# A change to a kernel

A Trainium2 kernel in raw Bass. Each change is traced through the code before it is run; then its result is given, and at the end why.

## The inputs

From the reference program:

~~~python
D_MODEL = 1024
BATCH = 1
SEQ = 512
DEPTH = 2
DA_HEADS = 4
DA_QK_DIM = 64
DA_V_DIM = 2 * DA_QK_DIM
DA_QK_WIDTH = DA_HEADS * 2 * DA_QK_DIM
DA_WIDTH = DA_HEADS * DA_V_DIM
ROPE_THETA = 500000.0
ROT_DIM = DA_QK_DIM // 4
Q_BLOCK = 128
HG_HEADS = 4
HG_K_DIM = 128
HG_V_DIM = 128
HG_K_WIDTH = HG_HEADS * HG_K_DIM
HG_V_WIDTH = HG_HEADS * HG_V_DIM
HG_CHUNK = 64
FFN_HIDDEN = -(-8 * D_MODEL // (3 * 256)) * 256
NORM_EPS = 1e-6
IN_SIZES = (DA_QK_WIDTH, DA_QK_WIDTH, DA_WIDTH,
            HG_K_WIDTH, HG_K_WIDTH, HG_K_WIDTH, HG_V_WIDTH, HG_V_WIDTH,
            D_MODEL, D_MODEL)
IN_WIDTH = sum(IN_SIZES)
DEPTH_2 = 1
N_Q_HEADS = 8
N_KV_HEADS = 2
HEAD_DIM = 64
Q_GROUP = N_Q_HEADS // N_KV_HEADS
ATTN_WIDTH = N_Q_HEADS * HEAD_DIM
KV_WIDTH = N_KV_HEADS * HEAD_DIM
WINDOW = 128
BLOCK = 128
N_BUCKETS = 32
MAX_DISTANCE = 128
NEG_INF = -1e30
SSM_WIDTH = D_MODEL // 2
SSM_GROUP = 16
SSM_GROUPS = SSM_WIDTH // SSM_GROUP
SSM_STATE = 64
DT_MIN = 1e-3
def setup_inputs(seed=0):
    out = dict(first_inputs(seed))
    for name, value in second_inputs(seed + 1).items():
        if name != "x":
            out[name + "_2"] = value
    return out
def setup_inputs(seed=0):
    import zlib
    import numpy as np
    out = dict(_drawn_inputs(seed))
    spreads = {}
    factors = {'da_norm': 3.727,
     'hg_norm': 6.02,
     'ffn_norm': 2.699,
     'sinks_2': 8.0,
     'lam_re_2': 64.0,
     'b_re_2': 3.062,
     'b_im_2': 3.071,
     'c_re_2': 3.086,
     'c_im_2': 3.091}
    for name, (base, spread) in spreads.items():
        noise = np.random.default_rng([zlib.crc32(name.encode()), seed]).standard_normal(out[name].shape)
        drawn = base * np.exp(spread * noise) if base else spread * noise
        out[name] = __import__('jax').numpy.asarray(drawn.astype(out[name].dtype))
    for name, factor in factors.items():
        out[name] = (out[name] * factor).astype(out[name].dtype)
    return out
~~~

## The kernel

This version passes the check below. Parts that the changes do not touch are left out, as marked.

~~~python
import math
from contextlib import ExitStack
import numpy as np
import concourse.bass as bass
from concourse import mybir
F32 = mybir.dt.float32
F32R = mybir.dt.float32r
I32 = mybir.dt.int32
U8 = mybir.dt.uint8
ALU = mybir.AluOpType
ACT = mybir.ActivationFunctionType
AX = mybir.AxisListType
ds = bass.ds
P = 128
D = 1024
S = 512
KD = D // P
TB = S // P
DEPTH = 2
HEADS = 4
BW = HEADS * P
FT = -(-8 * D // (3 * 256)) * 2
# ... lines 23 to 28 left out
U_BFF, U_BQ, U_BI, U_ATT, U_BG, U_GATES, U_WA, U_WB, U_WO, U_GU, U_DN, U_LAYER = (
    0, 2, 3, 4, 7, 8, 12, 13, 14, 16, 27, 33)
J_WA, J_WB, J_WO, J_GU, J_DN, J_LAYER = 12, 14, 16, 18, 29, 31
QH, KVH, HD = 8, 2, 64
D_FF = 4 * D
GROUPS, GC, NS = 32, 16, 64
PAIRS = GROUPS // 2
CT = 8
# ... lines 37 to 47 left out
R_ATTN, R_FFN, R_DA, R_HG, R_LB, R_FINAL, R_PRE2, R_POST2, R_MPRE2, R_MPOST2, R_ALL = (
    0, 16, 32, 40, 48, 64, 72, 80, 88, 96, 104)
L_ATTN, L_FFN, L_DA, L_HG, L_LB, L_OMLB, L_NLAM, L_ALL = 0, 8, 16, 20, 24, 32, 40, 41
KB = 1024
class Signal:
    def __init__(self, sem, per_layer=0, credit=0):
        self.sem, self.per, self.credit = sem, per_layer, credit
    def at(self, layer, k):
        return layer * self.per + (k + self.credit)
# ... lines 57 to 60 left out
def t5_bucket(d, buckets=32, most=128):
    exact = buckets // 2
    if d < exact:
# ... lines 64 to 70 stand in the diff
    def sb(name, shape, dt=F32):
        return ctx.enter_context(nc.sbuf_tensor(name, shape, dt))
    def sem(name, per_layer=0, credit=0):
        return Signal(ctx.enter_context(nc.semaphore(name)), per_layer, credit)
    xT = sb("xT", [P, KD, S])
    h_hi_at = nc.sbuf_base
    h_hi = sb("h_hi", [P, KD, S], F32R)
    h_lo_at = nc.sbuf_base
    h_lo = sb("h_lo", [P, KD, S], F32R)
# ... lines 80 to 83 left out
    ones = sb("ones", [P, 2])
    par = sb("par", [P, R_ALL])
    lay = sb("lay", [P, DEPTH, L_ALL])
    cur = sb("cur", [P, L_ALL])
# ... lines 88 to 93 left out
    small = sb("small", [P, 64])
# ... lines 95 to 103 left out
    def at(name, kb, shape, dt=F32):
        n = 4 * int(np.prod(shape[1:])) if dt != U8 else int(np.prod(shape[1:]))
# ... lines 106 to 111 stand in the diff
    pos_i = at("pos_i", 24, [P, TB], I32)
    pos_f = at("pos_f", 25, [P, TB])
# ... lines 114 to 126 left out
    ob = at("ob", 40, [P, HEADS, S])
# ... lines 128 to 135 left out
    oa = at("oa", 32, [P, HEADS, S])
    sq_b = at("sq_b", 0, [P, HEADS, S])
    sq_a = at("sq_a", 16, [P, HEADS, S])
# ... lines 139 to 142 left out
    o_hi = at("o_hi", 64, [P, 2 * HEADS, S], F32R)
    o_lo = at("o_lo", 80, [P, 2 * HEADS, S], F32R)
# ... lines 145 to 147 left out
    hid_hi = at("hid_hi", 0, [P, FT, S], F32R)
    hid_lo = at("hid_lo", 44, [P, FT, S], F32R)
# ... lines 150 to 161 left out
    bias = at("bias", 86.5, [P, QH, 2 * P])
# ... lines 163 to 198 left out
    HT2 = D_FF // P // 2
    hid2_hi = at("hid2_hi", 0, [P, HT2, S], F32R)
    hid2_lo = at("hid2_lo", 32, [P, HT2, S], F32R)
    y2 = at("y2", 64, [P, KD, S])
    r2 = at("r2", 80, [P, 2, S])
    hq2 = at("hq2", 84, [P, 2, S])
    x_out = at("x_out", 0, [P, TB, D])
# ... lines 206 to 212 stand in the diff
    lo_done = sem("lo_done", credit=2)
# ... lines 214 to 218 left out
    setup_pe = sem("setup_pe")
# ... lines 220 to 231 stand in the diff
    x_done = sem("x_done", 2 * KD, credit=KD)
# ... lines 233 to 262 left out
    f_sig = sem("f_sig", FT)
    f_mul = sem("f_mul", FT, credit=2)
    f_hid = sem("f_hid", FT)
    f_lod = sem("f_lod", FT)
    st_out = sem("st_out")
    block = ctx.enter_context(nc.Block())
    def w_src(m, s, src, eng):
# ... lines 270 to 272 left out
        for half in (slice(0, 64), slice(64, P)):
            eng.dma_start(dst[half], src[half]).then_inc(raw_in[s].sem, 16)
    def split_hi(act, m, s):
        act.wait_ge(raw_in[s].sem, m * 32 + 32)
        act.wait_ge(tick.sem, m * 4 + (2 * s + 2))
        act.copy(w_hi[:, s, :], raw[:, s, :]).then_inc(hi_done.sem, 1)
# ... lines 279 to 286 left out
    def bank_ready(pe, jm, b):
        pe.wait_ge(psum_free[b].sem, jm + 1)
    def pe_feature(pe, m, s, jm, b, x_hi, x_lo, k_wait=None):
        unit_ready(pe, m, s)
        bank_ready(pe, jm, b)
        wh = w_hi[:, s, :].rearrange("p (k c) -> p k c", k=KD)
        wl = w_lo[:, s, :].rearrange("p (k c) -> p k c", k=KD)
        for j in range(2):
            for k in range(KD):
                if k_wait is not None and j == 0:
                    k_wait(k)
                c = slice(j * P, (j + 1) * P)
                mm = triple(pe, psG[:, 2 * b + j, :], wh[:, k, c], wl[:, k, c], x_hi[:, k, :], x_lo[:, k, :],
                            k == 0, k == KD - 1)
            mm.then_inc(tick.sem, 1)
# ... lines 302 to 313 left out
    def pe_branch(pe, m, s, jm, x_hi, x_lo, k0):
# ... lines 315 to 317 left out
        for j in range(4):
            if j % 2 == 0:
                bank_ready(pe, jm, j // 2)
            for k in range(4):
                c = slice(j * P, (j + 1) * P)
                mm = triple(pe, psG[:, j, :], wh[:, k, c], wl[:, k, c], x_hi[:, k0 + k, :], x_lo[:, k0 + k, :],
# ... lines 324 to 372 stand in the diff
    def h_lo_t(k):
        return h_lo[:, k, :]
    T_ATTN, T_DA, T_FFN = 0, KD, KD + HEADS
    def halves(x, h):
        return x[:, :, :].rearrange("p a (n two i) -> p (a n) two i", two=2, i=h)
# ... lines 378 to 442 left out
    def far_pe(pe, layer, a):
# ... lines 444 to 448 left out
        for s in range(TB):
            k, q = (Kf, Qf) if s < 2 else (Kb, Qb)
            t0 = 2 * P if s < 2 else 0
# ... lines 452 to 534 left out
    def attention_act(act, layer):
        for it in range(STEPS + 1):
            if it < STEPS:
                if it >= 2:
                    act.wait_ge(w_done.sem, w_done.at(layer, it - 1))
                for c in range(2):
                    act.wait_ge(sc_max.sem, sc_max.at(layer, 2 * it + c + 1))
                    act.activation(prob[:, it % 2, c, :], psG[:, 2 * (it % 2) + c, :], ACT.Exp,
                                   bias=stat[:, it % 2, c:c + 1],
# ... lines 544 to 617 left out
        for r, src in rows:
# ... lines 619 to 636 left out
    def setup_dve(dve):
# ... lines 638 to 693 left out
        dve.drain()
# ... lines 695 to 701 stand in the diff
        act.wait_ge(setup.sem, 2)
        act.activation(small[:, 54:58], small[:, 50:54], ACT.Exp)
# ... lines 704 to 706 left out
    def layer_sync(sp, l):
# ... lines 708 to 725 left out
        with sp.Fori(0, 2) as i:
            for u in range(6):
                k0 = KD * (u % 3)
                rows = slice(k0 * P, min(k0 + KD, FT) * P)
                w_src(m + i * 3 + (U_DN + u // 2), u % 2, w("w_down", rows, ds(i * 512 + UC * (u // 3), UC)), sp)
    def layer_pe(pe, l):
# ... lines 732 to 738 stand in the diff
            level_pe(pe, l, lv)
            u = 6 + lv
            pe_token(pe, um + u // 2, u % 2, jm + u // 2, u % 2)
        mate_pe(pe, l)
# ... lines 743 to 752 stand in the diff
        pe.wait_ge(n_lo.sem, n_lo.at(l, T_DA + HEADS))
        for u in range(2):
            pe_branch(pe, um + U_WA, u, jm + (J_WA + u), o_hi, o_lo, 0)
        pe.wait_ge(g_lo.sem, g_lo.at(l, HEADS))
        for u in range(2):
            pe_branch(pe, um + U_WB, u, jm + (J_WB + u), o_hi, o_lo, HEADS)
        def merged_tile(k):
            pe.wait_ge(m_lod.sem, m_lod.at(l, k + 1))
# ... lines 761 to 793 stand in the diff
            for j in range(2):
                act.wait_ge(tick.sem, T(m, s, j))
                a = 2 * (u % 2) + j
                src = psG[:, 2 * s + j, :]
# ... lines 798 to 817 left out
        for a in range(HEADS):
            act.wait_ge(far_mm.sem, far_mm.at(l, a + 1))
            if a >= 2:
                act.wait_ge(av_mm.sem, av_mm.at(l, a - 1))
# ... lines 822 to 832 stand in the diff
            for j in range(2):
# ... lines 834 to 837 left out
        for a in range(HEADS):
            act.wait_ge(g_mul.sem, g_mul.at(l, a + 1))
            act.copy(o_hi[:, HEADS + a, :], ob[:, a, :]).then_inc(g_hi.sem, 1)
# ... lines 841 to 851 left out
        for u in range(4):
            split_hi(act, um + (U_WA + 1 + u // 2), u % 2)
            if u >= 2:
                for k in range(4 * (u - 2), 4 * (u - 2) + 4):
                    act.wait_ge(m_sum.sem, m_sum.at(l, k + 1))
# ... lines 857 to 864 stand in the diff
            for j in range(2):
# ... lines 866 to 868 left out
            split_hi(act, m + 1, 1)
            for j in range(2):
# ... lines 871 to 884 stand in the diff
                c = 4 * d + a
                lb, omlb = cur[:, L_LB + c:L_LB + c + 1], cur[:, L_OMLB + c:L_OMLB + c + 1]
                t = Tx[:, d, a * S:(a + 1) * S]
                dve.tensor_scalar(t, t, omlb, lb, ALU.mult, ALU.add)
# ... lines 889 to 897 left out
        level_update(dve, 2 * P)
# ... lines 899 to 912 stand in the diff
        for a in range(HEADS):
            dve.wait_ge(g_hi.sem, g_hi.at(l, a + 1))
            dve.tensor_tensor(o_lo[:, HEADS + a, :], ob[:, a, :], o_hi[:, HEADS + a, :].bitcast(F32),
                              ALU.subtract).then_inc(g_lo.sem, 1)
        dve.wait_ge(g_sig.sem, g_sig.at(l, 3))
        for u in range(2):
            for j in range(4):
                dve.wait_ge(tick.sem, T(um + U_WA, u, j // 2))
# ... lines 921 to 924 left out
        for u in range(2):
            for j in range(4):
                dve.wait_ge(tick.sem, T(um + U_WB, u, j // 2))
# ... lines 928 to 932 left out
            for t in range(4 * u, 4 * u + 4):
                dve.tensor_tensor(ga[:, t, :], ga[:, t, :], gb[:, t, :], ALU.add).then_inc(m_sum.sem, 1)
# ... lines 935 to 938 left out
        with dve.Fori(0, 2) as i:
            for s in range(2):
                for j in range(2):
                    dve.wait_ge(tick.sem, T(um + i + U_WO, s, j))
# ... lines 943 to 950 stand in the diff
            for j in range(2):
# ... lines 952 to 960 left out
            for j in range(2):
                dve.wait_ge(f_hid.sem, f_hid.at(l, 0) + i * 2 + (j + 1))
                dve.tensor_tensor(hid_lo[:, ds(i * 2 + j, 1), :].rearrange("p a t -> p (a t)"), ht[:, j, :],
                                  hid_hi[:, ds(i * 2 + j, 1), :].bitcast(F32).rearrange("p a t -> p (a t)"),
                                  ALU.subtract).then_inc(f_lod.sem, 1)
        with dve.Fori(0, 2) as i:
            for c in range(2):
                for j in range(2):
                    u = 3 * c + 2
                    dve.wait_ge(tick.sem, T(um + i * 3 + (U_DN + u // 2), u % 2, j))
# ... lines 971 to 977 stand in the diff
    (K_GLU, K_WA, K_WS, K_WO, K_FA, K_DA, K_FB, K_DB) = 13, 15, 19, 23, 27, 35, 39, 47
    def un(k):
        return step(UB, 0, k)
# ... lines 981 to 1006 left out
    y_ok = sem("y_ok")
    x2_ok = sem("x2_ok")
    f2_r, f2_q, f2_hid, f2_lod = sem("f2_r"), sem("f2_q", credit=2), sem("f2_hid"), sem("f2_lod")
    o_tr, o_cp = sem("o_tr"), sem("o_cp")
    def second_sync(sp):
# ... lines 1012 to 1014 left out
        sp.wait_ge(x_done.sem, x_done.at(DEPTH, 0))
        with nc.allow_non_contiguous_dma(reason="small parameter layouts"):
            sp.dma_start(s_lam[0:16, :], io["lam_re_2"].rearrange("o (q g) p -> (o q) (g p)", g=2)).then_inc(ld2.sem, 16)
            sp.dma_start(s_lam[16:32, :], io["lam_im_2"].rearrange("o (q g) p -> (o q) (g p)", g=2)).then_inc(ld2.sem, 16)
            sp.dma_start(s_rows[:, :], io["log_dt_2"].rearrange("o (q g) -> (o q) g", g=2)).then_inc(ld2.sem, 16)
# ... lines 1020 to 1023 left out
            for r, name in enumerate(("c_re_2", "c_im_2")):
                src = io[name].rearrange("o (t g) c p -> (o g c) t p", t=4)
                for dup in range(2):
                    sp.dma_start(c_tok[:, r, :, dup, :], src).then_inc(ld2.sem, 16)
            sp.dma_start(t5_rb[:, :], io["rel_bias_2"].rearrange("b h -> h b")).then_inc(ld2.sem, 16)
            sp.dma_start(sink[:, :], io["sinks_2"].rearrange("o h -> (o h)").partition_broadcast(P)).then_inc(ld2.sem, 16)
# ... lines 1030 to 1062 left out
        for half, vf, vd in ((0, V_FA, V_DA), (1, V_FB, V_DB)):
# ... lines 1064 to 1067 left out
            with sp.Fori(0, 4) as i:
                for s in range(2):
                    r0 = (half * HT2 + KD * s) * P
                    w_src(i + (UB + vd // 2), s, io["w_ff_out_2"][0, r0:r0 + D, ds(i * UC, UC)]
# ... lines 1072 to 1089 stand in the diff
        pool.affine_select(out=exch[:, :], in_=exch[:, :], compare_op=ALU.not_equal, fill=1.0, base=-(P - 1),
                           pattern=[[1, P]], channel_multiplier=1).then_inc(consts.sem, 1)
    def tables_dve(dve):
# ... lines 1093 to 1099 left out
        lo = 0
        while lo < P:
            b = t5_bucket(lo)
            hi = lo
# ... lines 1104 to 1107 left out
            lo = hi
# ... lines 1109 to 1176 left out
        for r in range(2):
            d.wait_ge(s2_pe.sem, 2 + r)
            for half in range(2):
                rows = slice(NS * half, NS * half + NS)
                src = psH[rows, 1 + r, :].rearrange("p (t g two c) -> p t g two c", t=4, two=2, c=GC)[:, :, :, half, :]
# ... lines 1182 to 1215 left out
    def rot_dve(dve):
# ... lines 1217 to 1234 left out
        for n in (1, 2, 4, 8, 16, 32):
# ... lines 1236 to 1246 left out
            tt(ro, ro, x, ALU.subtract)
            tt(io_, io_, y, ALU.add)
# ... lines 1249 to 1256 stand in the diff
            pe_feature(pe, *un(V_Q + k), *jn(V_Q + k), h_hi, h_lo, first_tile if k == 0 else None)
        m, s = un(V_KV)
        jm, b = jn(V_KV)
# ... lines 1260 to 1273 left out
        for v in range(2):
            m, s = un(V_U + v)
            jm, b = jn(V_U + v)
# ... lines 1277 to 1280 left out
            for t in range(4):
                for k in range(KD):
                    cut = "p (m i) -> p i m"
                    hh = h_hi[:, k, :].rearrange(cut, i=4)[:, t]
                    hl = h_lo[:, k, :].rearrange(cut, i=4)[:, t]
                    out = psG[:, 2 * b + t // 2, (t % 2) * UC:(t % 2 + 1) * UC]
                    mm = triple(pe, out, hh, hl, wh[:, k, :], wl[:, k, :], k == 0, k == KD - 1)
# ... lines 1288 to 1294 stand in the diff
                for r in range(2):
# ... lines 1296 to 1313 left out
        for n in range(9):
            if n < 8:
                blk_n, g = n // 2, n % 2
                rows = slice(HD * g, HD * g + HD)
                k0 = max(blk_n - 1, 0) * P
# ... lines 1319 to 1400 left out
        def merged_tile(k):
# ... lines 1402 to 1428 stand in the diff
                    mm = pe.transpose(psH[:, n % 4, k * P:(k + 1) * P], xT[:, 4 * h + k, t * P:(t + 1) * P],
                                      ident[:, :])
                mm.then_inc(o_tr.sem, 1)
    def pe_branch2(pe, k, j, x_hi, x_lo):
# ... lines 1433 to 1437 left out
        for t in range(nt):
            jm, b = jn(j + t // 2)
            if t % 2 == 0:
                bank_ready(pe, jm, b)
            for kk in range(4):
                c = slice(t * P, (t + 1) * P)
                mm = triple(pe, psG[:, 2 * b + t % 2, :], wh[:, kk, c], wl[:, kk, c], x_hi[:, kk, :], x_lo[:, kk, :],
                            kk == 0, kk == 3)
            if t % 2:
                mm.then_inc(tick.sem, 1)
# ... lines 1448 to 1457 stand in the diff
            for j in range(2):
                act.wait_ge(tick.sem, Tn(k, j))
                for i in range(2):
                    mm = act.copy(q2[HD * k:HD * k + HD, 2 * j + i, :], psG[HD * i:HD * i + HD, 2 * b + j, :])
# ... lines 1462 to 1468 left out
        act.copy(v2[:, :, :].rearrange("p t c -> p (t c)"), psG[:, 2 * b + 1, :]).then_inc(psum_free[b].sem, 1)
# ... lines 1470 to 1529 left out
        for f in range(4):
            act.wait_ge(z_tr.sem, f + 1)
            src = psH[:, f, :].rearrange("p (j c) -> p c j", j=CT)
            act.copy(z2[:, f, :].rearrange("p (c j) -> p c j", j=CT), src)
        act.drain()
        for f in range(4):
            act.activation(z_w[:, 0, f, :], z2[:, f, :], ACT.Square).then_inc(z_sq.sem, 1)
        for f in range(4):
            act.wait_ge(z_in.sem, f + 1)
            act.activation(z_w[:, 1, f, :], z_w[:, 0, f, :], ACT.Sigmoid, scale=GELU).then_inc(z_sg.sem, 1)
        for f in range(4):
            act.wait_ge(z_ok.sem, f + 1)
            act.copy(z_hi[:, f, :], z2[:, f, :]).then_inc(z_hid.sem, 1)
        for f in range(4):
            act.copy(o2_hi[:, f, :], q2[:, f, :]).then_inc(o2_hid.sem, 1)
# ... lines 1545 to 1551 left out
        for f in range(4):
            act.wait_ge(zz_ok.sem, f + 1)
            act.copy(zz_hi[:, f, :], z2[:, f, :]).then_inc(zz_hid.sem, 1)
        for k in range(2):
            split_next(act, V_WA + k)
        for k in range(2):
            split_next(act, V_WS + k)
            for t in range(4 * k, 4 * k + 4):
                act.wait_ge(m2_sum.sem, t + 1)
# ... lines 1561 to 1570 stand in the diff
                    m = i + (UB + vf // 2)
                    split_hi(act, m + 1, s)
                    b = step(0, kf % 2, s)[1]
                    for j in range(2):
                        t = 2 * s + j
                        act.wait_ge(f2_q.sem, i * 4 + (16 * half + t - 1 + f2_q.credit))
# ... lines 1577 to 1579 left out
                    for j in range(2):
                        t = 2 * s + j
                        act.wait_ge(f2_q.sem, i * 4 + (16 * half + t + 1 + f2_q.credit))
                        act.copy(hid2_hi[:, ds(i * 4 + t, 1), :].rearrange("p a t -> p (a t)"), hq2[:, j, :])\
# ... lines 1584 to 1603 stand in the diff
        dve.wait_ge(s2_act.sem, 3)
# ... lines 1605 to 1674 left out
        tt(him[:, :, :], him[:, :, :], s_tmp[:, 1], ALU.add).then_inc(h_ok.sem, 1)
# ... lines 1676 to 1683 left out
        for f in range(4):
            dve.wait_ge(z_hid.sem, f + 1)
            tt(z_lo[:, f, :], z2[:, f, :], z_hi[:, f, :].bitcast(F32), ALU.subtract).then_inc(z_lod.sem, 1)
        for f in range(4):
            dve.wait_ge(o2_hid.sem, f + 1)
            tt(o2_lo[:, f, :], q2[:, f, :], o2_hi[:, f, :].bitcast(F32), ALU.subtract).then_inc(o2_lod.sem, 1)
# ... lines 1690 to 1692 left out
        for f in range(4):
            dve.wait_ge(zz_hid.sem, f + 1)
            tt(zz_lo[:, f, :], z2[:, f, :], zz_hi[:, f, :].bitcast(F32), ALU.subtract).then_inc(zz_lod.sem, 1)
        dve.wait_ge(g2_sig.sem, 1)
        for k0, v0, gate in ((K_WA, V_WA, g2a), (K_WS, V_WS, g2b)):
            for u in range(2):
                for j in range(4):
# ... lines 1700 to 1702 left out
                    if j % 2:
                        mm.then_inc(psum_free[jn(k0 + 2 * u + j // 2)[1]].sem, 1)
# ... lines 1705 to 1707 left out
                for t in range(4 * u, 4 * u + 4):
                    tt(g2a[:, t, :], g2a[:, t, :], g2b[:, t, :], ALU.add).then_inc(m2_sum.sem, 1)
                for t in range(4 * u, 4 * u + 4):
                    dve.wait_ge(m2_hid.sem, t + 1)
                    tt(m2_lo[:, t, :], g2a[:, t, :], m2_hi[:, t, :].bitcast(F32), ALU.subtract).then_inc(m2_lod.sem, 1)
        for k in range(4):
            b = jn(K_WO + k)[1]
            for j in range(2):
# ... lines 1716 to 1725 stand in the diff
                    dve.drain()
                    for j in range(2):
                        t = 2 * s + j
                        dve.wait_ge(f2_r.sem, i * 4 + (16 * half + t + 1))
                        tt(hq2[:, j, :], r2[:, j, :], r2[:, j, :], ALU.mult).then_inc(f2_q.sem, 1)
                    for j in range(2):
                        t = 2 * s + j
                        dve.wait_ge(f2_hid.sem, i * 4 + (16 * half + t + 1))
                        tt(hid2_lo[:, ds(i * 4 + t, 1), :].rearrange("p a t -> p (a t)"), hq2[:, j, :],
                           hid2_hi[:, ds(i * 4 + t, 1), :].bitcast(F32).rearrange("p a t -> p (a t)"),
                           ALU.subtract).then_inc(f2_lod.sem, 1)
            for c in range(4):
                b = jn(kd + c)[1]
                for j in range(2):
                    dve.wait_ge(tick.sem, Tn(vd + 2 * c + 1, j))
                    y = y2[:, 2 * c + j, :]
                    if half == 0:
                        mm = dve.tensor_copy(y, psG[:, 2 * b + j, :])
# ... lines 1744 to 1760 stand in the diff
        with sp.Fori(0, DEPTH) as l:
# ... lines 1762 to 1764 left out
    def _(pool):
        setup_pool(pool)
        second_pool(pool)
        with pool.Fori(0, ALL_PAIRS) as m:
            for s in range(2):
                pool.wait_ge(hi_done.sem, m * 2 + (s + 1))
                pool.tensor_tensor(w_lo[:, s, :], raw[:, s, :], w_hi[:, s, :].bitcast(F32), ALU.subtract)\
                    .then_inc(lo_done.sem, 1)
    @block.scalar
    def _(act):
# ... lines 1775 to 1780 stand in the diff
    @block.vector
    def _(dve):
        setup_dve(dve)
        with dve.Fori(0, DEPTH) as l:
            layer_dve(dve, l)
        second_dve(dve)
# ... lines 1787 to 1792 stand in the diff
_INS = ["x", "positions", "w_in", "da_lambda", "da_norm", "hg_lb_logits", "hg_norm", "w_a", "w_b", "w_o", "attn_norm",
# ... lines 1794 to 1797 left out
def kernel(**inputs):
# ... lines 1799 to 1803 left out
    arrays, io = {}, {}
    for name in _INS:
        a = _np.ascontiguousarray(inputs[name])
        arrays[f"in_{name}_dram"] = a
        io[name] = nc.dram_tensor(f"in_{name}_dram", a.shape, _mybir.dt.from_np(a.dtype), kind="ExternalInput").ap()
    io["out"] = nc.dram_tensor("out_0_dram", (1, S, D), F32, kind="ExternalOutput").ap()
# ... lines 1810 to 1812 left out
~~~

## The check

Each version is built for the chip and then run in the instruction-level simulator with its race detector on. The run must end, and the outputs must be finite and agree with the reference within bounds. A version can fail by a data race, a semaphore race, a deadlock, NaN or inf, wrong values, a read of memory that it has not written, or a refusal by the build. The simulator fills memory that was never written with NaN and refuses most reads of bytes that still belong to an earlier tile.

## Change 1, to the kernel above

~~~diff
--- before.py
+++ after.py
@@ -64,7 +64,7 @@
         return d
     f = np.float32(np.log(np.float32(d) / np.float32(exact))) / np.float32(math.log(most / exact))
     return min(exact + int(np.float32(f) * np.float32(buckets - exact)), buckets - 1)
-def build_kernel(nc, io, stop_after=None):
+def build_kernel(nc, io):
     with ExitStack() as ctx:
         build_in(nc, io, ctx)
 def build_in(nc, io, ctx):
@@ -106,6 +106,7 @@
         assert kb * KB + n <= ARENA, name
         return nc.alloc_sbuf_tensor_at(name, shape, dt, offset=base + int(kb * KB))
     h_tmp = nc.alloc_sbuf_tensor_at("h_tmp", [P, KD, S], F32, offset=h_lo_at)
+    rms = at("rms", 104, [P, S])
     x_tok = at("x_tok", 0, [P, TB, D])
     par_rows = at("par_rows", 16, [R_ALL, P])
     lam_rows = at("lam_rows", 20, [P, DEPTH * 4, 64])
@@ -206,7 +207,7 @@
     t5_dram = nc.dram_tensor("t5_dram", (QH, 3 * P), F32, kind="Internal").ap()
     psG = ctx.enter_context(nc.psum_tensor("psG", [P, 4, S], F32))
     psH = ctx.enter_context(nc.psum_tensor("psH", [P, 4, S], F32))
-    NORMS = 4
+    DNORMS, HNORMS = 2, 2
     NT = 2 * KD + HEADS
     raw_in = [sem("raw_in0"), sem("raw_in1")]
     hi_done = sem("hi_done")
@@ -220,12 +221,8 @@
     setup_act = sem("setup_act")
     x_tr = sem("x_tr")
     x_cp = sem("x_cp")
-    x_cp2 = sem("x_cp2")
-    n_sq = sem("n_sq", NORMS)
-    n_ss = sem("n_ss", NORMS)
-    n_sd = sem("n_sd", NORMS)
-    n_rs = sem("n_rs", NORMS)
-    n_rb = sem("n_rb", NORMS)
+    n_sq, n_ss, n_sd, n_rs, n_rb = (sem(name, HNORMS) for name in ("n_sq", "n_ss", "n_sd", "n_rs", "n_rb"))
+    d_sq, d_ss, d_sd = sem("d_sq", DNORMS * 4), sem("d_ss", DNORMS), sem("d_sd", DNORMS)
     n_tmp = sem("n_tmp", NT)
     n_hi = sem("n_hi", NT)
     n_lo = sem("n_lo", NT)
@@ -324,49 +321,64 @@
                             k == 0, k == 3)
             if j % 2:
                 mm.then_inc(tick.sem, 1)
-    def norm_act(act, layer, i, t0, src, sq, groups, width, tmp=None, hi=None):
+    def square_pair(act, layer, i, pair, src):
+        two = slice(2 * pair, 2 * pair + 2)
+        act.activation(h_tmp[:, two, :], src[:, two, :], ACT.Square).then_inc(d_sq.sem, 1)
+    def sum_pair(pe, layer, i, pair):
+        pe.wait_ge(d_sq.sem, d_sq.at(layer, 4 * i + pair + 1))
+        for k in (2 * pair, 2 * pair + 1):
+            mm = pe.matmul(psH[:, 0, :], ones[:, 0:1].broadcast_to([P, P]), h_tmp[:, k, :],
+                           start=k == 0, stop=k == KD - 1)
+        if pair == 3:
+            mm.then_inc(d_ss.sem, 1)
+    def rms_act(act, layer, i):
+        act.wait_ge(d_ss.sem, d_ss.at(layer, i + 1))
+        act.activation(rms[:, :], psH[:, 0, :], ACT.Sqrt, scale=1.0 / D, bias=eps_ap).then_inc(d_sd.sem, 1)
+    def inverse_rms(dve, layer, i):
+        dve.wait_ge(d_sd.sem, d_sd.at(layer, i + 1))
+        dve.reciprocal(rms[:, :], rms[:, :])
+        dve.drain()
+    def split_act(act, layer, t0, tmp, hi, n):
+        for k in range(n):
+            act.wait_ge(n_tmp.sem, n_tmp.at(layer, t0 + k + 1))
+            act.copy(hi(k), tmp[:, k, :]).then_inc(n_hi.sem, 1)
+    def split_dve(dve, layer, t0, src, tmp, gain, scale, hi, lo, n):
+        for k in range(n + 1):
+            if k < n:
+                dve.scalar_tensor_tensor(out=tmp[:, k, :], in0=src[:, k, :], scalar=gain[:, k:k + 1],
+                                         in1=scale(k), op0=ALU.mult, op1=ALU.mult).then_inc(n_tmp.sem, 1)
+            if k > 0:
+                dve.wait_ge(n_hi.sem, n_hi.at(layer, t0 + k))
+                dve.tensor_tensor(lo(k - 1), tmp[:, k - 1, :], hi(k - 1).bitcast(F32), ALU.subtract)\
+                   .then_inc(n_lo.sem, 1)
+    def rms_split_dve(dve, layer, i, t0, gain):
+        inverse_rms(dve, layer, i)
+        split_dve(dve, layer, t0, xT, h_tmp, gain, lambda k: rms[:, :], h_hi_t, h_lo_t, KD)
+    def norm_act(act, layer, i, src, sq):
         act.activation(sq, src, ACT.Square).then_inc(n_sq.sem, 1)
         act.wait_ge(n_ss.sem, n_ss.at(layer, i + 1))
-        act.activation(small[:, 0:TB * len(groups)], psH[:, 0, 0:TB * len(groups)], ACT.Sqrt,
-                       scale=1.0 / width, bias=eps_ap).then_inc(n_sd.sem, 1)
-        if hi is not None:
-            for k in range(sum(len(g) for g in groups)):
-                act.wait_ge(n_tmp.sem, n_tmp.at(layer, t0 + k + 1))
-                act.copy(hi(k), tmp[:, k, :]).then_inc(n_hi.sem, 1)
-    def norm_pe(pe, layer, i, sq, groups):
+        act.activation(small[:, 0:TB * HEADS], psH[:, 0, 0:TB * HEADS], ACT.Sqrt,
+                       scale=1.0 / P, bias=eps_ap).then_inc(n_sd.sem, 1)
+    def norm_sum_pe(pe, layer, i, sq):
         pe.wait_ge(n_sq.sem, n_sq.at(layer, i + 1))
-        for g, tiles in enumerate(groups):
+        for g in range(HEADS):
             for t in range(TB):
-                for n, k in enumerate(tiles):
-                    mm = pe.matmul(psH[:, 0, g * TB + t:g * TB + t + 1], sq[:, k, t * P:(t + 1) * P],
-                                   ones[:, 0:1], start=n == 0, stop=n == len(tiles) - 1)
+                mm = pe.matmul(psH[:, 0, g * TB + t:g * TB + t + 1], sq[:, g, t * P:(t + 1) * P],
+                               ones[:, 0:1], start=True, stop=True)
         mm.then_inc(n_ss.sem, 1)
+    def norm_spread_pe(pe, layer, i):
         pe.wait_ge(n_rs.sem, n_rs.at(layer, i + 1))
-        for g in range(len(groups)):
+        for g in range(HEADS):
             for t in range(TB):
                 c = g * TB + t
                 mm = pe.matmul(psH[:, g, t * P:(t + 1) * P], small[:, 16 + c:17 + c].broadcast_to([P, P]),
                                ident[:, :], start=True, stop=True)
         mm.then_inc(n_rb.sem, 1)
-    def norm_dve_head(dve, layer, i, groups):
-        n = TB * len(groups)
+    def norm_dve_head(dve, layer, i):
+        n = TB * HEADS
         dve.wait_ge(n_sd.sem, n_sd.at(layer, i + 1))
         dve.reciprocal(small[:, 16:16 + n], small[:, 0:n]).then_inc(n_rs.sem, 1)
         dve.wait_ge(n_rb.sem, n_rb.at(layer, i + 1))
-    def norm_dve_split(dve, layer, i, t0, src, tmp, gain, groups, hi, lo):
-        norm_dve_head(dve, layer, i, groups)
-        n = sum(len(g) for g in groups)
-        for k in range(n + 1):
-            if k < n:
-                g = next(j for j, tiles in enumerate(groups) if k in tiles)
-                dve.scalar_tensor_tensor(out=tmp[:, k, :], in0=src[:, k, :], scalar=gain[:, k:k + 1],
-                                         in1=psH[:, g, :], op0=ALU.mult, op1=ALU.mult).then_inc(n_tmp.sem, 1)
-            if k > 0:
-                dve.wait_ge(n_hi.sem, n_hi.at(layer, t0 + k))
-                dve.tensor_tensor(lo(k - 1), tmp[:, k - 1, :], hi(k - 1).bitcast(F32), ALU.subtract)\
-                   .then_inc(n_lo.sem, 1)
-    ALL8 = [list(range(KD))]
-    EACH4 = [[k] for k in range(HEADS)]
     eps_ap = small[:, 48:49]
     def h_hi_t(k):
         return h_hi[:, k, :]
@@ -695,7 +707,8 @@
         for k in range(KD):
             dve.wait_ge(x_tr.sem, k + 1)
             dve.tensor_copy(xT[:, k, :], psH[:, k % TB, :]).then_inc(x_cp.sem, 1)
-        dve.drain().then_inc(x_done.sem, KD)
+            if k % 2:
+                dve.drain().then_inc(x_done.sem, 2)
     def setup_act_part(act):
         act.wait_ge(setup.sem, 1)
         act.activation(lbw[:, 1:3], lbw[:, 1:3], ACT.Exp)
@@ -732,7 +745,6 @@
         um, jm = l * U_LAYER, l * J_LAYER
         def first_tile(k):
             pe.wait_ge(n_lo.sem, n_lo.at(l, T_ATTN + k + 1))
-        norm_pe(pe, l, 0, h_tmp, ALL8)
         for u in range(6):
             pe_feature(pe, um + u // 2, u % 2, jm + u // 2, u % 2, h_hi, h_lo, first_tile if u == 0 else None)
         for lv in range(8):
@@ -743,10 +755,12 @@
         for a in range(HEADS):
             far_pe(pe, l, a)
             hgrn_out_pe(pe, l, a)
-        norm_pe(pe, l, 1, sq_b, EACH4)
+        norm_sum_pe(pe, l, 0, sq_b)
+        norm_spread_pe(pe, l, 0)
         qk_pe(pe, l)
         attention_pe(pe, l)
-        norm_pe(pe, l, 2, sq_a, EACH4)
+        norm_sum_pe(pe, l, 1, sq_a)
+        norm_spread_pe(pe, l, 1)
         with pe.Fori(0, 5) as i:
             for s in range(2):
                 pe_feature(pe, um + i + U_BG, s, jm + i + U_BG, s, h_hi, h_lo)
@@ -761,33 +775,41 @@
         for u in range(4):
             pe_feature(pe, um + (U_WO + u // 2), u % 2, jm + (J_WO + u // 2), u % 2, m_hi, m_lo,
                        merged_tile if u == 0 else None)
-        norm_pe(pe, l, 3, h_tmp, ALL8)
+            if u:
+                sum_pair(pe, l, 1, u - 1)
+        sum_pair(pe, l, 1, 3)
+        def ffn_tile(k):
+            pe.wait_ge(n_lo.sem, n_lo.at(l, T_FFN + k + 1))
         with pe.Fori(0, FT // 2) as i:
-            pe.wait_ge(n_lo.sem, n_lo.at(l, NT))
             for s in range(2):
-                pe_feature(pe, um + i + U_GU, s, jm + i + J_GU, s, h_hi, h_lo)
-        with pe.Fori(0, 2) as i:
-            pe.wait_ge(f_lod.sem, f_lod.at(l, FT))
-            for c in range(2):
-                bank_ready(pe, jm + i + J_DN, c)
-                for v in range(3):
-                    u = 3 * c + v
-                    pe_part(pe, um + i * 3 + (U_DN + u // 2), u % 2, c, hid_hi, hid_lo, KD * v,
-                            min(KD, FT - KD * v), v == 0, v == 2)
-    def pe_part(pe, m, s, b, x_hi, x_lo, k0, nk, first, last):
+                pe_feature(pe, um + i + U_GU, s, jm + i + J_GU, s, h_hi, h_lo, ffn_tile if s == 0 else None)
+        for p in range(4):
+            bank_ready(pe, jm + (J_DN + p // 2), p % 2)
+            for v in range(3):
+                u = 3 * p + v
+                def hidden_tile(k, v=v):
+                    pe.wait_ge(f_lod.sem, f_lod.at(l, KD * v + k + 1))
+                pe_part(pe, um + (U_DN + u // 2), u % 2, p % 2, hid_hi, hid_lo, KD * v,
+                        min(KD, FT - KD * v), v == 0, v == 2, hidden_tile if p == 0 else None)
+                if p and v == 0:
+                    sum_pair(pe, l + 1, 0, p - 1)
+        sum_pair(pe, l + 1, 0, 3)
+    def pe_part(pe, m, s, b, x_hi, x_lo, k0, nk, first, last, k_wait=None):
         unit_ready(pe, m, s)
         wh = w_hi[:, s, 0:nk * UC].rearrange("p (k c) -> p k c", k=nk)
         wl = w_lo[:, s, 0:nk * UC].rearrange("p (k c) -> p k c", k=nk)
         for j in range(2):
             for k in range(nk):
+                if k_wait is not None and j == 0:
+                    k_wait(k)
                 c = slice(j * P, (j + 1) * P)
                 mm = triple(pe, psG[:, 2 * b + j, :], wh[:, k, c], wl[:, k, c], x_hi[:, k0 + k, :],
                             x_lo[:, k0 + k, :], first and k == 0, last and k == nk - 1)
             mm.then_inc(tick.sem, 1)
     def layer_act(act, l):
         um = l * U_LAYER
-        act.wait_ge(x_done.sem, x_done.at(l, 0))
-        norm_act(act, l, 0, T_ATTN, xT[:, :, :], h_tmp[:, :, :], ALL8, D, h_tmp, h_hi_t)
+        rms_act(act, l, 0)
+        split_act(act, l, T_ATTN, h_tmp, h_hi_t, KD)
         for u in range(6):
             m, s = um + u // 2, u % 2
             split_hi(act, m + 1, s)
@@ -822,11 +844,12 @@
             act.copy(s_far[:, a % 2, :, :].rearrange("p s t -> p (s t)"),
                      psH[:, 0:2, :].rearrange("p a t -> p (a t)")).then_inc(far_cp.sem, 1)
         act.wait_ge(av_cp.sem, av_cp.at(l, HEADS))
-        norm_act(act, l, 1, 0, ob[:, :, :], sq_b[:, :, :], EACH4, P)
+        norm_act(act, l, 0, ob[:, :, :], sq_b[:, :, :])
         qk_act(act, l)
         attention_act(act, l)
         act.wait_ge(oa_cp.sem, oa_cp.at(l, HEADS))
-        norm_act(act, l, 2, T_DA, oa[:, :, :], sq_a[:, :, :], EACH4, P, oa, lambda k: o_hi[:, k, :])
+        norm_act(act, l, 1, oa[:, :, :], sq_a[:, :, :])
+        split_act(act, l, T_DA, oa, lambda k: o_hi[:, k, :], HEADS)
         for u in range(2):
             m, s = um + U_BG, u
             split_hi(act, m + 1, s)
@@ -857,8 +880,13 @@
                     act.copy(m_hi[:, k, :], ga[:, k, :]).then_inc(m_hid.sem, 1)
         for u in range(4):
             split_hi(act, um + (U_WO + 1 + u // 2), u % 2)
+            if u:
+                act.wait_ge(x_done.sem, x_done.at(l, 2 * u))
+                square_pair(act, l, 1, u - 1, xT)
         act.wait_ge(x_done.sem, x_done.at(l, KD))
-        norm_act(act, l, 3, T_FFN, xT[:, :, :], h_tmp[:, :, :], ALL8, D, h_tmp, h_hi_t)
+        square_pair(act, l, 1, 3, xT)
+        rms_act(act, l, 1)
+        split_act(act, l, T_FFN, h_tmp, h_hi_t, KD)
         with act.Fori(0, FT // 2) as i:
             m = um + i + U_GU
             split_hi(act, m + 1, 0)
@@ -871,14 +899,18 @@
                 act.wait_ge(f_mul.sem, f_mul.at(l, 0) + i * 2 + (j + 1))
                 act.copy(hid_hi[:, ds(i * 2 + j, 1), :].rearrange("p a t -> p (a t)"), ht[:, j, :])\
                    .then_inc(f_hid.sem, 1)
-        with act.Fori(0, 2) as i:
-            for u in range(6):
-                split_hi(act, um + i * 3 + (U_DN + 1 + u // 2), u % 2)
+        for u in range(12):
+            split_hi(act, um + (U_DN + 1 + u // 2), u % 2)
+            if u % 3 == 0 and u:
+                act.wait_ge(x_done.sem, x_done.at(l, KD + 2 * (u // 3)))
+                square_pair(act, l + 1, 0, u // 3 - 1, xT)
+        act.wait_ge(x_done.sem, x_done.at(l, 2 * KD))
+        square_pair(act, l + 1, 0, 3, xT)
     def layer_dve(dve, l):
         um = l * U_LAYER
         dve.tensor_copy(cur[:, :], lay[:, ds(l, 1), :].rearrange("p a c -> p (a c)"))
         dve.drain()
-        norm_dve_split(dve, l, 0, T_ATTN, xT, h_tmp, cur[:, L_ATTN:L_ATTN + KD], ALL8, h_hi_t, h_lo_t)
+        rms_split_dve(dve, l, 0, T_ATTN, cur[:, L_ATTN:L_ATTN + KD])
         for d in range(2):
             dve.wait_ge(b_sig.sem, b_sig.at(l, 2 * d + 2))
             for a in range(HEADS):
@@ -899,14 +931,15 @@
         for a in range(HEADS):
             dve.wait_ge(av_mm.sem, av_mm.at(l, a + 1))
             dve.tensor_copy(ob[:, a, :], psH[:, 2 + a % 2, :]).then_inc(av_cp.sem, 1)
-        norm_dve_head(dve, l, 1, EACH4)
+        norm_dve_head(dve, l, 0)
         for a in range(HEADS):
             dve.scalar_tensor_tensor(out=ob[:, a, :], in0=ob[:, a, :], scalar=cur[:, L_HG + a:L_HG + a + 1],
                                      in1=psH[:, a, :], op0=ALU.mult, op1=ALU.mult)
         rope(dve, l)
         attention_dve(dve, l)
-        norm_dve_split(dve, l, 2, T_DA, oa, oa, cur[:, L_DA:L_DA + HEADS], EACH4,
-                       lambda k: o_hi[:, k, :], lambda k: o_lo[:, k, :])
+        norm_dve_head(dve, l, 1)
+        split_dve(dve, l, T_DA, oa, oa, cur[:, L_DA:L_DA + HEADS], lambda k: psH[:, k, :],
+                  lambda k: o_hi[:, k, :], lambda k: o_lo[:, k, :], HEADS)
         for a in range(HEADS):
             dve.wait_ge(g_sig.sem, g_sig.at(l, a // 2 + 1))
             dve.tensor_tensor(ob[:, a, :], ob[:, a, :], sg[:, a, :], ALU.mult).then_inc(g_mul.sem, 1)
@@ -943,8 +976,8 @@
                     x = xT[:, ds(i * 4 + (2 * s + j), 1), :].rearrange("p a t -> p (a t)")
                     mm = dve.tensor_tensor(x, x, psG[:, 2 * s + j, :], ALU.add)
                 mm.then_inc(psum_free[s].sem, 1)
-        dve.drain().then_inc(x_done.sem, KD)
-        norm_dve_split(dve, l, 3, T_FFN, xT, h_tmp, cur[:, L_FFN:L_FFN + KD], ALL8, h_hi_t, h_lo_t)
+                dve.drain().then_inc(x_done.sem, 2)
+        rms_split_dve(dve, l, 1, T_FFN, cur[:, L_FFN:L_FFN + KD])
         with dve.Fori(0, FT // 2) as i:
             m = um + i + U_GU
             dve.drain()
@@ -971,7 +1004,7 @@
                     x = xT[:, ds(i * 4 + (2 * c + j), 1), :].rearrange("p a t -> p (a t)")
                     mm = dve.tensor_tensor(x, x, psG[:, 2 * c + j, :], ALU.add)
                 mm.then_inc(psum_free[c].sem, 1)
-        dve.drain().then_inc(x_done.sem, KD)
+                dve.drain().then_inc(x_done.sem, 2)
     UB, JB = DEPTH * U_LAYER, DEPTH * J_LAYER
     (V_Q, V_KV, V_U, V_G, V_GLU, V_WA, V_WS, V_WO, V_FA, V_DA, V_FB, V_DB) = (
         0, 2, 3, 5, 13, 14, 16, 18, 22, 30, 38, 46)
@@ -1072,18 +1105,9 @@
                           .rearrange("(k p) c -> p k c", p=P), sp)
         out = io["out"].rearrange("a (t p) d -> p (a t) d", p=P)
         for t in range(TB):
-            sp.wait_ge(o_cp.sem, 2 * t + 2)
+            sp.wait_ge(o_cp.sem, TB + t + 1)
             sp.dma_start(out[:, t, :], x_out[:, t, :]).then_inc(st_out.sem, 16)
         sp.wait_ge(st_out.sem, 16 * TB)
-    def norm2_act(act, i, src, width=D, split=None):
-        act.activation(h_tmp[:, :, :], src, ACT.Square).then_inc(n_sq.sem, 1)
-        act.wait_ge(n_ss.sem, n_ss.at(DEPTH, i + 1))
-        act.activation(small[:, 0:TB], psH[:, 0, 0:TB], ACT.Sqrt, scale=1.0 / width, bias=eps_ap)\
-           .then_inc(n_sd.sem, 1)
-        if split is not None:
-            for k in range(KD):
-                act.wait_ge(n_tmp.sem, n_tmp.at(DEPTH, split + k + 1))
-                act.copy(h_hi[:, k, :], h_tmp[:, k, :]).then_inc(n_hi.sem, 1)
     def second_pool(pool):
         pool.memset(exch[:, :], 0.0).then_inc(consts.sem, 1)
         pool.wait_ge(consts.sem, 7)
@@ -1249,8 +1273,8 @@
             dve.drain()
     def second_pe(pe):
         pe.wait_ge(consts.sem, 8)
-        norm_pe(pe, DEPTH, 0, h_tmp, ALL8)
-        norm_pe(pe, DEPTH, 1, h_tmp, ALL8)
+        for p in range(4):
+            sum_pair(pe, DEPTH, 1, p)
         def first_tile(k):
             pe.wait_ge(n_lo.sem, n_lo.at(DEPTH, k + 1))
         for k in range(2):
@@ -1288,7 +1312,6 @@
                 if t % 2:
                     mm.then_inc(tick.sem, 1)
             if v == 0:
-                pe.wait_ge(n_rb.sem, n_rb.at(DEPTH, 2))
                 pe.wait_ge(s2_dve.sem, 1)
                 pe.transpose(psH[:, 0, 0:16], s_log[:, :, :].rearrange("q g p -> q (g p)"), ident[0:16, 0:16])
                 pe.transpose(psH[:, 0, 16:48], s_lam[:, :], ident[0:32, 0:32]).then_inc(s2_pe.sem, 1)
@@ -1402,27 +1425,36 @@
             pe.wait_ge(m2_lod.sem, k + 1)
         for k in range(4):
             pe_feature(pe, *un(V_WO + k), *jn(K_WO + k), m2_hi, m2_lo, merged_tile if k == 0 else None)
-        norm_pe(pe, DEPTH, 2, h_tmp, ALL8)
-        norm_pe(pe, DEPTH, 3, h_tmp, ALL8)
-        pe.wait_ge(n_lo.sem, n_lo.at(DEPTH, 2 * KD))
+            if k:
+                sum_pair(pe, DEPTH, 2, k - 1)
+        sum_pair(pe, DEPTH, 2, 3)
+        for p in range(4):
+            sum_pair(pe, DEPTH, 3, p)
+        def mlp_tile(k):
+            pe.wait_ge(n_lo.sem, n_lo.at(DEPTH, KD + k + 1))
         for half, vf, kf, vd, kd in ((0, V_FA, K_FA, V_DA, K_DA), (1, V_FB, K_FB, V_DB, K_DB)):
             with pe.Fori(0, 4) as i:
                 for s in range(2):
                     jm, b = step(JB + kf // 2, kf % 2, s)
-                    pe_feature(pe, i + (UB + vf // 2), s, i + jm, b, h_hi, h_lo)
-            pe.wait_ge(f2_lod.sem, HT2 * (half + 1))
+                    pe_feature(pe, i + (UB + vf // 2), s, i + jm, b, h_hi, h_lo,
+                               mlp_tile if half == 0 and s == 0 else None)
             for c in range(4):
                 jm, b = jn(kd + c)
                 bank_ready(pe, jm, b)
                 for v in range(2):
                     m, s = un(vd + 2 * c + v)
-                    pe_part(pe, m, s, b, hid2_hi, hid2_lo, KD * v, KD, v == 0, v == 1)
-        norm_pe(pe, DEPTH, 4, h_tmp, ALL8)
-        for t in range(TB):
-            for h in range(2):
-                n = 2 * t + h
-                if n == 0:
-                    pe.wait_ge(x2_ok.sem, 4)
+                    def hidden_tile(k, v=v, half=half):
+                        pe.wait_ge(f2_lod.sem, HT2 * half + KD * v + k + 1)
+                    pe_part(pe, m, s, b, hid2_hi, hid2_lo, KD * v, KD, v == 0, v == 1,
+                            hidden_tile if c == 0 else None)
+                    if half and c and v == 0:
+                        sum_pair(pe, DEPTH, 4, c - 1)
+        sum_pair(pe, DEPTH, 4, 3)
+        for h in range(2):
+            for t in range(TB):
+                n = TB * h + t
+                if t == 0:
+                    pe.wait_ge(x2_ok.sem, 2 * KD + 4 * h + 4)
                 if n >= 4:
                     pe.wait_ge(o_cp.sem, n - 3)
                 for k in range(4):
@@ -1448,10 +1480,12 @@
     def bank2(j, t):
         return 2 * jn(j + t // 2)[1] + t % 2
     def second_act(act):
-        act.wait_ge(x_done.sem, x_done.at(DEPTH, 0))
-        norm2_act(act, 0, xT[:, :, :])
-        act.wait_ge(x2_ok.sem, 1)
-        norm2_act(act, 1, xT[:, :, :], split=0)
+        rms_act(act, DEPTH, 0)
+        for p in range(4):
+            act.wait_ge(x2_ok.sem, 2 * p + 2)
+            square_pair(act, DEPTH, 1, p, xT)
+        rms_act(act, DEPTH, 1)
+        split_act(act, DEPTH, 0, h_tmp, h_hi_t, KD)
         for k in range(2):
             split_next(act, V_Q + k)
             b = jn(k)[1]
@@ -1561,10 +1595,17 @@
                 act.copy(m2_hi[:, t, :], g2a[:, t, :]).then_inc(m2_hid.sem, 1)
         for k in range(4):
             split_next(act, V_WO + k)
-        act.wait_ge(y_ok.sem, 1)
-        norm2_act(act, 2, y2[:, :, :])
-        act.wait_ge(x2_ok.sem, 2)
-        norm2_act(act, 3, xT[:, :, :], split=KD)
+            if k:
+                act.wait_ge(y_ok.sem, k)
+                square_pair(act, DEPTH, 2, k - 1, y2)
+        act.wait_ge(y_ok.sem, 4)
+        square_pair(act, DEPTH, 2, 3, y2)
+        rms_act(act, DEPTH, 2)
+        for p in range(4):
+            act.wait_ge(x2_ok.sem, KD + 2 * p + 2)
+            square_pair(act, DEPTH, 3, p, xT)
+        rms_act(act, DEPTH, 3)
+        split_act(act, DEPTH, KD, h_tmp, h_hi_t, KD)
         for half, vf, kf in ((0, V_FA, K_FA), (1, V_FB, K_FB)):
             with act.Fori(0, 4) as i:
                 for s in range(2):
@@ -1584,20 +1625,20 @@
                            .then_inc(f2_hid.sem, 1)
             for k in range(8):
                 split_next(act, (V_DA, V_DB)[half] + k)
-        act.wait_ge(y_ok.sem, 2)
-        norm2_act(act, 4, y2[:, :, :])
+                if half and k % 2 == 0 and k:
+                    act.wait_ge(y_ok.sem, 4 + k // 2)
+                    square_pair(act, DEPTH, 4, k // 2 - 1, y2)
+        act.wait_ge(y_ok.sem, 8)
+        square_pair(act, DEPTH, 4, 3, y2)
+        rms_act(act, DEPTH, 4)
     def lg_w(n):
         return lg[:, :, 0:(2 * P if n // 2 else P)]
-    def norm2_dve(dve, i, src, gain, out):
-        norm_dve_head(dve, DEPTH, i, ALL8)
+    def second_dve(dve):
+        inverse_rms(dve, DEPTH, 0)
         for k in range(KD):
-            mm = dve.scalar_tensor_tensor(out=out[:, k, :], in0=src[:, k, :], scalar=gain[:, k:k + 1],
-                                          in1=psH[:, 0, :], op0=ALU.mult, op1=ALU.mult)
-        return mm
-    def second_dve(dve):
-        norm2_dve(dve, 0, xT, par[:, R_FINAL:R_FINAL + KD], xT)
-        dve.drain().then_inc(x2_ok.sem, 1)
-        norm_dve_split(dve, DEPTH, 1, 0, xT, h_tmp, par[:, R_PRE2:R_PRE2 + KD], ALL8, h_hi_t, h_lo_t)
+            dve.scalar_tensor_tensor(out=xT[:, k, :], in0=xT[:, k, :], scalar=par[:, R_FINAL + k:R_FINAL + k + 1],
+                                     in1=rms[:, :], op0=ALU.mult, op1=ALU.mult).then_inc(x2_ok.sem, 1)
+        rms_split_dve(dve, DEPTH, 1, 0, par[:, R_PRE2:R_PRE2 + KD])
         tables_dve(dve)
         dve.wait_ge(u_tr.sem, 1)
         e_dve(dve)
@@ -1716,10 +1757,9 @@
                 dve.wait_ge(tick.sem, Tn(V_WO + k, j))
                 mm = dve.tensor_copy(y2[:, 2 * k + j, :], psG[:, 2 * b + j, :])
             mm.then_inc(psum_free[b].sem, 1)
-        dve.drain().then_inc(y_ok.sem, 1)
+            dve.drain().then_inc(y_ok.sem, 1)
         post_dve(dve, 2, R_POST2)
-        dve.drain().then_inc(x2_ok.sem, 1)
-        norm_dve_split(dve, DEPTH, 3, KD, xT, h_tmp, par[:, R_MPRE2:R_MPRE2 + KD], ALL8, h_hi_t, h_lo_t)
+        rms_split_dve(dve, DEPTH, 3, KD, par[:, R_MPRE2:R_MPRE2 + KD])
         for half, vf, kf, vd, kd in ((0, V_FA, K_FA, V_DA, K_DA), (1, V_FB, K_FB, V_DB, K_DB)):
             with dve.Fori(0, 4) as i:
                 for s in range(2):
@@ -1744,17 +1784,21 @@
                     else:
                         mm = tt(y, y, psG[:, 2 * b + j, :], ALU.add)
                 mm.then_inc(psum_free[b].sem, 1)
-        dve.drain().then_inc(y_ok.sem, 1)
+                if half:
+                    dve.drain().then_inc(y_ok.sem, 1)
         post_dve(dve, 4, R_MPOST2)
-        dve.drain().then_inc(x2_ok.sem, 2)
         for n in range(8):
             dve.wait_ge(o_tr.sem, n + 1)
-            dve.tensor_copy(x_out[:, n // 2, (n % 2) * S:(n % 2 + 1) * S], psH[:, n % 4, :]).then_inc(o_cp.sem, 1)
+            dve.tensor_copy(x_out[:, n % TB, (n // TB) * S:(n // TB + 1) * S], psH[:, n % 4, :]).then_inc(o_cp.sem, 1)
     def post_dve(dve, i, r):
-        norm2_dve(dve, i, y2, par[:, r:r + KD], y2)
-        dve.drain()
-        for k in range(KD):
-            dve.tensor_tensor(xT[:, k, :], xT[:, k, :], y2[:, k, :], ALU.add)
+        inverse_rms(dve, DEPTH, i)
+        for k in range(KD + 1):
+            if k < KD:
+                dve.scalar_tensor_tensor(out=y2[:, k, :], in0=y2[:, k, :], scalar=par[:, r + k:r + k + 1],
+                                         in1=rms[:, :], op0=ALU.mult, op1=ALU.mult)
+            dve.drain()
+            if k:
+                dve.tensor_tensor(xT[:, k - 1, :], xT[:, k - 1, :], y2[:, k - 1, :], ALU.add).then_inc(x2_ok.sem, 1)
     @block.sync
     def _(sp):
         setup_sync(sp)
@@ -1775,6 +1819,9 @@
         setup_act_part(act)
         split_hi(act, 0, 0)
         split_hi(act, 0, 1)
+        for p in range(4):
+            act.wait_ge(x_done.sem, 2 * p + 2)
+            square_pair(act, 0, 0, p, xT)
         with act.Fori(0, DEPTH) as l:
             layer_act(act, l)
         second_act(act)
@@ -1787,6 +1834,8 @@
     @block.tensor
     def _(pe):
         setup_pe_part(pe)
+        for p in range(4):
+            sum_pair(pe, 0, 0, p)
         with pe.Fori(0, DEPTH) as l:
             layer_pe(pe, l)
         second_pe(pe)
~~~

### Trace

1. Hunks in order.
   - `build_kernel` loses an argument.
   - `rms` is placed at arena 104 KB, 2 KB per partition.
   - `NORMS` becomes `DNORMS, HNORMS = 2, 2`. `x_cp2` goes. `d_sq` (8 per layer), `d_ss` and `d_sd` (2 each) appear.
   - New helpers: `square_pair` (ACT, `h_tmp`), `sum_pair` (PE, `psH[:, 0, :]`), `rms_act`, `inverse_rms`, `split_act`, `split_dve`. The head norms are renumbered 0 and 1.
   - `setup_dve`: `x_done` rises by 2 after each odd k.
   - `layer_pe`, `layer_act` and `layer_dve`: pairwise sums inside W_O and down, per-tile waits `ffn_tile` and `hidden_tile`, and down unrolled.
   - Second part: `sp` waits `TB + t + 1`; `norm2_*` goes; an `n_rb` wait goes; `x2_ok` counts tiles; `y_ok` counts pairs; output transposes run h-major; `post_dve` is pipelined.
   - Engine blocks: the `(0, 0)` squares and sums run before the layer loop.

2. `d_sq` values. Setup gives 4 and each layer 8, so 20 after two layers. `d_sq.at(2, 4)` is 16+4 = 20. In layer 0, `(l, 1)` waits 5..8 and `(l + 1, 0)` waits 9..12. `d_ss`: setup 1, plus 2 per layer, makes 5 = `at(2, 1)`. Norm `(DEPTH, 4)` ends at `d_sq` 36 and `d_ss` 9, matching five second-part norms. The counts agree.

3. `x_done`. Setup gives 4×2 = 8. W_O gives 2×2 drains of 2, and so does down: 16 per layer. `at(l, 2 * u)` for u=1, l=0 is 10, the first W_O drain. Down at u=3 waits `at(l, 10)` = 18, its first drain. The `sp` wait `at(DEPTH, 0)` = 40 = 8+32.

4. Does W_O lock up? At u, ACT splits for PE unit u+2, then waits for DVE's drain of unit u-1. PE runs unit u and then `sum_pair(u - 1)`. The ACT square needs the tick of unit u at most, which PE gives before it blocks. Unit u+1 uses weights split at u-1. In down, u=3 splits after unit 3's tick and waits for output pair 0. PE has run p=1, v=0 before `sum_pair(0)`. The trips at u=6 and u=9 are alike, and pair 3 follows all units. There is no cycle.

5. Down indices: `u = 3 * p + v` runs 0..11 and pair `U_DN + u // 2` reaches U_DN+5. For p=2, v=0 it is U_DN+3, as the old i=1 gave. `hidden_tile` waits reach 16+6 = 22 = FT. Later p need no wait, because p=0 covered all tiles.

6. `h_tmp` sits on `h_lo`. Could a square overwrite `h_lo` under a matmul? In layers the first square waits for `x_done`, raised after W_O or down ticks. Those matmuls follow the h readers, and the Trainium skill (TensorE: Matmul & The Clock Gate) states that MATMULs complete in program order. `split_dve` overwrites `h_tmp` only after `d_sd`, which follows `d_ss`, raised on the last sum. `lo(k - 1)` waits for `n_hi`, so ACT has read the shared bytes.

7. `rms` reuse. `rms_act(act, DEPTH, 1)` needs all four squares, the last behind `x2_ok` 8, which follows DVE's eighth read. Norm 3 needs `x2_ok` 16. That increment sits on the last add, after `dve.drain()` behind the last scaling read. The arena neighbours at 104 KB and the value of `ARENA` are in left-out lines, so nothing is concluded from them. In `inverse_rms` a drain stands between the reciprocal and its reader.

8. Second part. The removed `n_rb` wait guarded DVE's read of `psH` bank 0. DVE now reads `rms`, and ACT's bank read precedes the `n_lo` that PE already waited for in `first_tile`. `sum_pair(DEPTH, 1, 0)` rewrites bank 0 after a square that waited for `x2_ok` 2, which DVE gives after `d_sd` for norm 0, so ACT's read has ended.

9. Output. `x2_ok` totals 8+8+8 = 24. h=0 waits 20, tiles 0..3; h=1 waits 24. n=4 waits `o_cp` 1 for bank 0. For t=0, `sp` waits `o_cp` 5, after copies n=0 and n=4, both halves of row block 0. For t=3 it waits 8. `post_dve` at k=0 has no add; k=8 adds tile 7 after a drain.

10. Setup is where waiting for the whole of x was dropped. DVE runs `dve.wait_ge(x_tr.sem, k + 1)` and `dve.tensor_copy(xT[:, k, :], psH[:, k % TB, :])`, with a drain and `x_done` +2 after k=1, 3, 5, 7. Tiles 0 and 4 both stand in `psH` bank 0. Formerly ACT's first square waited `x_done.at(0, 0)` = 8, so PE's first sum into bank 0 followed every copy.

11. Now ACT runs `act.wait_ge(x_done.sem, 2 * p + 2)`; p=0 needs 2, which is copies 0 and 1. `square_pair` then gives `d_sq` 1. PE, after `setup_pe_part`, waits `d_sq` ≥ 1 and issues `pe.matmul(psH[:, 0, :], ..., start=k == 0, ...)` for k=0. Does that follow the copy of tile 4 out of bank 0?

12. From `d_sq` 1 PE knows copies 0 and 1. The transposes of tiles 4..7 need banks 0..3 released, that is copies 0..3; tile 7 needs `x_cp` 4. Tile 4's copy raises `x_cp` to 5, and no printed wait of PE before the matmul demands 5. PE's own order puts the matmul after transpose 4, yet says nothing of DVE's read. The squares for p=2 and p=3 cover copies 4..7, but gate only k=4..7 of the sum, too late for k=0. The left-out body of `setup_pe_part` could hold a later `x_cp` wait; none is printed.

13. Consequence. DVE's read of bank 0 for tile 4 and PE's overwrite of it are unordered. The Trainium skill (PSUM) says a TensorE write and a VectorE read on one bank and quadrant raise a collision, and that PSUM must be semaphore-guarded by bank. A late copy would also put partial sums into `xT[:, 4, :]`. Two weight splits ahead of ACT's squares lengthen the gap in practice, but are not an order.

14. Forecast: the counts, indices and later reuses close. The first fault met is the setup one: `sum_pair(pe, 0, 0, 0)` writes `psH` bank 0 while DVE's copy of x tile 4 from it may be outstanding. A data race report is expected, with the unseen tail of `setup_pe_part` as the main uncertainty.

Verdict before the run: it fails with a data race (chance of passing: 35 in 100).

### Result

The version failed with a data race.

~~~text
PsumBankConflict: PSUM bank conflict (core 0): DVE READ(psH) and the earlier PE WRITE(psH) both use PSUM bank 4, partitions 0-31, and nothing orders them: the earlier instruction is PE instruction #35 and engine DVE is only synchronized with PE instructions through #21.
Prior Instruction I-4732 :  PE Matmult out=[dt.float32@psH_set:[[2048, 128], [1, 512]]] in=[dt.float32@h_tmp_49_set+512:[[4096, 128], [1, 512]], dt.float32@ones_set:[[2, 128], [0, 128]]] start_tensor_calc=False stop_tensor_calc=False tile_size=(128, 128) tile_position=(0, 0) 
Current Instruction I-2782 : DVE TensorCopy wait:S[x_tr]>=5 out=[dt.float32@xT_set+2048:[[4096, 128], [1, 512]]] in=[dt.float32@psH_set:[[2048, 128], [1, 512]]]  update:S[x_cp]++1
~~~

## Trying a fix

Step 12 found this fault. PE Matmult #35 is the first sum into `psH` bank 0, which the message calls bank 4. The DVE TensorCopy with `x_tr` >= 5 is tile 4's copy, and its own update takes `x_cp` to 5, the count PE must await.

~~~diff
--- before.py
+++ after.py
@@ -1835,4 +1835,5 @@
     def _(pe):
         setup_pe_part(pe)
+        pe.wait_ge(x_cp.sem, TB + 1)
         for p in range(4):
             sum_pair(pe, 0, 0, p)
~~~

Each setup copy raises `x_cp` by one, in DVE order, so `TB + 1` = 5 covers both tiles that bank 0 held, and the sums write no other bank. The increments to 6, 7 and 8 follow the counted ones. DVE needs nothing from these sums to finish its copies, so no deadlock arises. The later sums follow squares gated by DVE work after its `psH` reads. What remains is a hidden user of `rms` at 104 KB. Chance of passing: 83 in 100.

The patched version passed the check.

The run confirms that PE's wait for `x_cp` 5 cures the reported conflict, although the patched version was not run on a chip. "PE Matmult #35 is the first sum" is loose to the point of error: `h_tmp` +512 with `start_tensor_calc=False` is the k=1 matmul, the second in `sum_pair(pe, 0, 0, 0)`. Of the copies 0 to 4, the wait newly holds the sum behind copy 4 alone: by step 12, PE's transposes of tiles 4 to 7 already had to follow copies 0 to 3. That part rests on the left-out body of `setup_pe_part`. Pair 0's square may still overlap copies 2 to 4. The pass alone proves no single other hunk.

## Why change 1 failed

The rule is in the Trainium skill's page on PSUM: a TensorE write and a VectorE read may not meet in one bank and quadrant, so PSUM is guarded by bank. The passing kernel kept it through `x_done.at(0, 0)` = 8: ACT squared only after all eight copies, and PE summed after ACT. A chip would be harmed if the two accesses overlapped, by `PSUM_COLLISION` and wrong data. No chip run shows it.

The trace in hindsight. The forecast was right, and steps 10 to 12 decided it. One side remark is false: step 8 says that the removed `n_rb` wait guarded DVE's read of `psH` bank 0. PE itself raised `n_rb`, on its spread matmuls, so that wait said nothing of DVE's read; the `n_lo` waits in `first_tile` ordered it. The conclusion of step 8, that the wait could go, is unaffected. The doubt over the unseen body of `setup_pe_part` is settled: the message calls PE's sum the earlier instruction and finds nothing that orders it with the copy that takes `x_cp` to 5, so PE had not waited for that count. Step 7 left the space around `rms` to unprinted lines; the patched version passed with `rms` in the same place. The trace named no second fault.

To carry over. When a whole-tensor wait is split into per-pair waits, check each PSUM bank that the newly early matmul writes: the last access of that bank by another engine must be ordered before the matmul, directly or through other waits, and not only the reads that produced the pair's inputs.
